# A change to a kernel

A Trainium2 kernel in Tile. Each change is traced through the code before it is run; then its result is given, and at the end why.

## The inputs

From the reference program:

~~~python
D_MODEL = 2048
BATCH = 1
SEQ = 256
DEPTH = 1
HEAD_DIM = 128
SB_HEADS = 6
SB_BLOCK = 128
DIL_GROUPS = ((128, 1), (512, 4), (2048, 16))
DIL_HEADS_PER_GROUP = 2
DIL_HEADS = DIL_HEADS_PER_GROUP * len(DIL_GROUPS)
GLA_HEADS = 4
GLA_DK = 128
GLA_DV = 256
GLA_GATE_RANK = 16
GLA_GATE_TAU = 16.0
GLA_CHUNK = 64
N_BRANCH = 3
D_FF = -(-8 * D_MODEL // (3 * 256)) * 256
N_MOD = 6
EPS = 1e-6
SB_W = SB_HEADS * HEAD_DIM
DIL_W = DIL_HEADS * HEAD_DIM
DIL_OUT_W = DIL_HEADS_PER_GROUP * HEAD_DIM
GLA_QK_W = GLA_HEADS * GLA_DK
GLA_V_W = GLA_HEADS * GLA_DV
IN_SPLITS = (SB_W, SB_W, SB_W, DIL_W, DIL_W, DIL_W, GLA_QK_W, GLA_QK_W, GLA_V_W, GLA_V_W, GLA_GATE_RANK, N_BRANCH * D_MODEL)
IN_WIDTH = sum(IN_SPLITS)
kernel_name = "hybrid_sb_dilated_gla_adaln_block"
_drawn_inputs = setup_inputs
def setup_inputs(seed: int = 0) -> dict:
    key = jax.random.key(seed)
    ks = jax.random.split(key, 20)
    L, D = DEPTH, D_MODEL
    def normal(k, shape, scale):
        return jax.random.normal(k, shape, jnp.float32) * scale
    return {
        "x": normal(ks[0], (BATCH, SEQ, D), 1.0),
        "c": normal(ks[1], (BATCH, D), 1.0),
        "w_ada": normal(ks[2], (L, D, N_MOD * D), 0.5 * D ** -0.5),
        "b_ada": normal(ks[3], (L, N_MOD * D), 0.02),
        "norm1_gain": 1.0 + normal(ks[4], (L, D), 0.02),
        "norm2_gain": 1.0 + normal(ks[5], (L, D), 0.02),
        "w_in": normal(ks[6], (L, D, IN_WIDTH), D ** -0.5),
        "sb_q_gain": 1.0 + normal(ks[7], (L, HEAD_DIM), 0.02),
        "sb_k_gain": 1.0 + normal(ks[8], (L, HEAD_DIM), 0.02),
        "dil_q_gain": 1.0 + normal(ks[9], (L, HEAD_DIM), 0.02),
        "dil_k_gain": 1.0 + normal(ks[10], (L, HEAD_DIM), 0.02),
        "w_gla_a": normal(ks[11], (L, GLA_GATE_RANK, GLA_QK_W), GLA_GATE_RANK ** -0.5),
        "b_gla_a": normal(ks[12], (L, GLA_QK_W), 0.02),
        "gla_out_gain": 1.0 + normal(ks[13], (L, GLA_DV), 0.02),
        "w_br_sb": normal(ks[14], (L, SB_W, D), SB_W ** -0.5),
        "w_br_dil": normal(ks[15], (L, DIL_OUT_W, D), DIL_OUT_W ** -0.5),
        "w_br_gla": normal(ks[16], (L, GLA_V_W, D), GLA_V_W ** -0.5),
        "w_out": normal(ks[17], (L, D, D), D ** -0.5),
        "w_ffn_in": normal(ks[18], (L, D, 2 * D_FF), D ** -0.5),
        "w_ffn_out": normal(ks[19], (L, D_FF, D), D_FF ** -0.5),
    }
def setup_inputs(seed=0):
    import zlib
    import numpy as np
    out = dict(_drawn_inputs(seed))
    spreads = {}
    factors = {'norm1_gain': 8.0,
     'norm2_gain': 8.0,
     'sb_q_gain': 28.673,
     'sb_k_gain': 30.827,
     'dil_q_gain': 8.0,
     'dil_k_gain': 8.0,
     'w_gla_a': 2.965,
     'b_gla_a': 41.957,
     'gla_out_gain': 8.0}
    for name, (base, spread) in spreads.items():
        noise = np.random.default_rng([zlib.crc32(name.encode()), seed]).standard_normal(out[name].shape)
        drawn = base * np.exp(spread * noise) if base else spread * noise
        out[name] = __import__('jax').numpy.asarray(drawn.astype(out[name].dtype))
    for name, factor in factors.items():
        out[name] = (out[name] * factor).astype(out[name].dtype)
    return out
~~~

## The kernel

This version passes the check below. Parts that the changes do not touch are left out, as marked.

~~~python
from contextlib import ExitStack, contextmanager, nullcontext
import numpy as np
import concourse.bass as bass
import concourse.tile as tile
from concourse import mybir
from concourse.masks import make_identity
from concourse._compat import with_exitstack
F32 = mybir.dt.float32
F32R = mybir.dt.float32r
U8 = mybir.dt.uint8
AF = mybir.ActivationFunctionType
ALU = mybir.AluOpType
AX = mybir.AxisListType
P = 128
T = 256
NT = T // P
D = 2048
KC = D // P
DFF = 5632
NB = 512
EPS = 1e-6
COL_A = 7680
COL_G = 7696
N_SB = 6
N_DIL = 6
N_GLA = 4
SEG_SHIFT1, SEG_SCALE1, SEG_GATE1, SEG_SHIFT2, SEG_SCALE2, SEG_GATE2 = range(6)
RATE_IN, RATE_MID, RATE_FFN = 0.8, 0.6, 0.4
DEFER = 4
AHEAD = 4000
WARM = (22, 43, 10, 3)
FIN = 13
GROUPS = ((0, 3), (3, 7), (7, 11), (11, 16))
PIECES = ((0, 3), (3, 4), (7, 4), (11, 2), (13, 3))
GLA_LEVELS = (1, 2, 4, 8, 16, 32, 64)
NFF = 11
RANK = 16
ROW_N1, ROW_N2, ROW_SBQ, ROW_SBK, ROW_DILQ, ROW_DILK, ROW_GB, ROW_GG = 16, 32, 48, 49, 50, 51, 52, 56
def shape_constants():
# ... lines 40 to 46 left out
    for window, dil in ((128, 1), (512, 4), (2048, 16)):
        ok = (delta >= 0) & (delta % dil == 0) & (delta <= window)
        dist.append(np.where(ok, delta, 1e30).astype(np.float32))
    dist = np.stack(dist, axis=1)
    masks = []
    for lv in GLA_LEVELS:
        seg = (i[:, None] // (2 * lv)) == (i[None, :] // (2 * lv))
        masks.append(seg & ((i[:, None] // lv) % 2 == 0) & ((i[None, :] // lv) % 2 == 1))
    masks.append(i[:, None] == i[None, :])
    masks = np.stack(masks, axis=1).astype(np.float32)
    return {"k_low": low, "k_causal": causal, "k_dist": dist, "k_lvl": masks}
@with_exitstack
def trunk(ctx: ExitStack, tc: tile.TileContext, I, out):
    nc = tc.nc
    const = ctx.enter_context(tc.tile_pool(name="const", bufs=1))
    slot = ctx.enter_context(tc.tile_pool(name="slot", bufs=1))
    wp = ctx.enter_context(tc.tile_pool(name="wp", bufs=4))
    sp = ctx.enter_context(tc.tile_pool(name="sp", bufs=3))
    psa = ctx.enter_context(tc.tile_pool(name="psa", bufs=4, space=bass.MemoryType.PSUM))
    psm = ctx.enter_context(tc.tile_pool(name="psm", bufs=4, space=bass.MemoryType.PSUM))
    far = ctx.enter_context(tc.tile_pool(name="far", bufs=1, space=bass.MemoryType.DRAM))
    uid = [0]
    def nm(base):
        uid[0] += 1
        return f"{base}_{uid[0]}"
    def S(tag, shape, dtype=F32):
        return slot.tile(shape, dtype, tag=tag, name=nm(tag))
    def small(shape, dtype=F32, bufs=8):
        return sp.tile(shape, dtype, tag="tiny", name=nm("tiny"), bufs=bufs)
    def scr(shape, dtype=F32):
        return sp.tile(shape, dtype, tag="scr", name=nm("scr"))
    def acc_bank(shape=None):
        return psa.tile(shape or [P, NB], F32, tag="acc", name=nm("acc"))
    def misc_bank(shape):
        return psm.tile(shape, F32, tag="misc", name=nm("misc"))
    @contextmanager
    def prio(offset=AHEAD):
        with tc.high_priority(offset=offset):
            start = tc.cur_priority
            yield
            n = tc.cur_priority - start
        tc.cur_priority += n
    state = {"rate": 0.0}
    bg = []
    after = []
    later = []
    def tick(n):
        state["due"] = state.get("due", 0.0) + n
        while state["due"] >= 1.0:
            state["due"] -= 1.0
            for work in (bg, after):
                if work and next(work[0], "end") == "end":
                    work.pop(0)
    def flush():
        while bg or after:
            tick(1)
    def load_weights(src, k0, k1, b, w=NB, spare=(), ahead=True):
        parts = []
        step = (2 * NB) // w
        with prio() if ahead else nullcontext():
            for ka in range(k0, k1, step):
                n = min(step, k1 - ka)
                raw = raw_tile(src, ka, b, n)
                i = len(spare) - (k1 - ka)
                if i >= 0:
                    hi = S(spare[i], [P, step, w], F32R)
                    lo = S(spare[i + 1], [P, step, w], F32R)
                else:
                    hi, lo = halves_room()
                with tc.issue_after(state["casts_after"]) if "casts_after" in state else nullcontext():
                    halve(hi[:, :n, :], lo[:, :n, :], raw[:, :n, :])
                parts += [(hi[:, i, :], lo[:, i, :]) for i in range(n)]
        return parts
    rooms = {"extra": (), "n": 0}
    def raw_tile(src, ka, b, n=2):
        i = rooms["n"] % (4 + len(rooms["extra"]))
        rooms["n"] += 1
        if i < 4:
            raw = wp.tile([P, 2, NB], F32, tag="raw", name=nm("raw"))
        else:
            raw = S(rooms["extra"][i - 4], [P, 2, NB])
        nc.sync.dma_start(raw[:, :n, :], src[b][:, ka : ka + n, :])
        return raw
    def halves_room():
        return [wp.tile([P, 2, NB], F32R, tag=tag, name=nm(tag), bufs=4) for tag in ("whi", "wlo")]
    def halve(hi, lo, raw):
        nc.scalar.copy(hi, raw)
        state["split"] = nc.vector.tensor_tensor(lo, raw, hi.bitcast(F32), op=ALU.subtract)
    def mm3(ps, lh, ll, rh, rl, start, stop, seeded=False):
        nc.tensor.matmul(ps, lh, rh, start=start, stop=False, skip_group_check=seeded)
        nc.tensor.matmul(ps, lh, rl, start=False, stop=False, skip_group_check=seeded)
        state["mm"] = nc.tensor.matmul(ps, ll, rh, start=False, stop=stop, skip_group_check=seeded)
    def block(pss, act, src, k0, k1, b, base=0, w=None, tiles=range(NT), go_on=False, more=False, seeded=False):
        if w is None:
            w = load_weights(src, k0, k1, b)
        for k in range(k0, k1):
            if (k - k0) % 2 == 0 and tiles[-1] == NT - 1:
                tick(state["rate"])
            if k - k0 == DEFER and later:
                with tc.issue_after(state["mm"].ins), prio():
                    later.pop()()
            wh, wl = w[k - k0]
            for t in tiles:
                h, l = act(base + k, t)
                mm3(pss[t], h, l, wh, wl, k == k0 and not go_on, k == k1 - 1 and not more, seeded)
    def split_from_psum(hi, lo, ps):
        nc.scalar.copy(hi, ps)
        nc.vector.tensor_tensor(lo, ps, hi.bitcast(F32), op=ALU.subtract)
    ident = const.tile([P, P], F32, name="ident")
    make_identity(nc, ident)
    made = next(i for i in reversed(nc.cur_bb.bb.instructions) if i.engine == mybir.EngineType.Pool)
    eps_c = const.tile([P, 3], F32, name="eps_c")
    nc.vector.memset(eps_c[:, 2:3], 1.0)
    ones_r = const.tile([P, P], F32R, name="ones_r")
    nc.vector.tensor_copy(ones_r, eps_c[:, 2:3].to_broadcast([P, P]))
    ones = ones_r.bitcast(F32)
    nc.vector.memset(eps_c[:, 0:1], EPS)
    nc.vector.memset(eps_c[:, 1:2], 1.5)
    nc.scalar.preload_act_table_set("natural_log_exp_and_others")
    first = prio(40000)
    first.__enter__()
    def by_chunk(name):
        return I[name].rearrange("o (k p) -> (o k) p", p=P)
    crow = S("H7", [P, P])
    nc.sync.dma_start(crow[0:KC, :], by_chunk("c"))
    c_ps = misc_bank([P, KC])
    c_turn = nc.tensor.transpose(c_ps, crow[:KC, :], ident[:KC, :KC])
    csil = const.tile([P, KC], F32, name="csil")
    ctmp = small([P, KC])
    nc.scalar.activation(ctmp, c_ps, AF.Exp, scale=-1.0)
    nc.vector.tensor_scalar(ctmp, ctmp, 1.0, None, op0=ALU.add)
    nc.vector.reciprocal(ctmp, ctmp)
    nc.vector.tensor_mul(csil, ctmp, c_ps)
    first.__exit__(None, None, None)
    rows = S("H6", [P, P])
    brow = S("H5", [P, P])
    vec = const.tile([P, 58], F32, name="vec")
    bada = const.tile([P, 96], F32, name="bada")
    def load_vectors():
        nc.sync.dma_start(rows[16:32, :], by_chunk("norm1_gain"))
        nc.sync.dma_start(brow[0:96, :], by_chunk("b_ada"))
        nc.sync.dma_start(rows[32:48, :], by_chunk("norm2_gain"))
        with tc.issue_after(made):
            for r, name in (
                (ROW_SBQ, "sb_q_gain"),
# ... lines 192 to 199 left out
    def turn_vectors():
        cols_ps = misc_bank([P, 64])
        nc.tensor.transpose(cols_ps[:, :58], rows[:58, :], ident[:58, :58])
        nc.scalar.copy(vec, cols_ps[:, :58])
        bada_ps = misc_bank([P, 96])
        state["row_turn"] = nc.tensor.transpose(bada_ps, brow[:96, :], ident[:96, :96])
        nc.scalar.copy(bada, bada_ps)
    def rsqrt_parts(ss, inv_n, shape):
        v = small(shape)
        nc.vector.tensor_scalar(v, ss, inv_n, EPS, op0=ALU.mult, op1=ALU.add)
        y = small(shape)
        nc.scalar.activation(y, v, AF.Ln)
        nc.scalar.activation(y, y, AF.Exp, scale=-0.5)
        z = small(shape)
        nc.vector.scalar_tensor_tensor(z, y, y, v, op0=ALU.mult, op1=ALU.mult)
        nc.vector.tensor_scalar(z, z, -0.5, 1.5, op0=ALU.mult, op1=ALU.add)
        return y, z
    def rsqrt(ss, inv_n, shape):
        v = small(shape)
        nc.vector.tensor_scalar(v, ss, inv_n, EPS, op0=ALU.mult, op1=ALU.add)
        y = small(shape)
        nc.scalar.activation(y, v, AF.Ln)
        nc.scalar.activation(y, y, AF.Exp, scale=-0.5)
        z = small(shape)
        nc.vector.tensor_mul(z, y, y)
        nc.vector.tensor_mul(z, z, v)
        nc.vector.tensor_scalar(z, z, -0.5, 1.5, op0=ALU.mult, op1=ALU.add)
        nc.vector.tensor_mul(y, y, z)
        return y
    w_ada = I["ada_rest"]
    def ada_mac(acc, raw, k):
        c = csil[:, k : k + 1]
        if k == 0:
            nc.vector.tensor_scalar(acc, raw, c, None, op0=ALU.mult)
        else:
            nc.vector.scalar_tensor_tensor(acc, raw, c, acc, op0=ALU.mult, op1=ALU.add)
    ADA_TAGS = ("T4", "T5", "OS0", "OS1", "OS2", "OD")
    mod1 = const.tile([P, 2, KC], F32, name="mod1")
    def ada_group(k0, k1, tags=ADA_TAGS, between=None):
# ... lines 239 to 242 left out
        for i in range(pieces):
# ... lines 244 to 247 left out
            for k in range(KC):
                with prio():
                    raw = S(tags[count % len(tags)], [P, 2, w])
                    nc.sync.dma_start(raw, I[f"ada_{a}_{m}"][k])
                    with tc.issue_after(state["macs_after"]) if "macs_after" in state else nullcontext():
                        ada_mac(acc, raw, k)
                count += 1
                if k < KC - 1:
                    yield
            if between is not None:
                between()
            with prio():
                c = slice(a - k0, a - k0 + m)
                sums = small([P, 2, m])
# ... lines 262 to 267 left out
    def column_sum(ps, acc):
        return nc.tensor.matmul(ps, acc, ones[:, 0:1], start=True, stop=True)
    def turned_sums(dst, acc, behind=None):
        n = dst.shape[1]
        ps = misc_bank([P, n, P])
        for i in range(n):
            with tc.issue_after(behind) if behind is not None else nullcontext():
                nc.tensor.transpose(ps[:, i, :], acc[:, i * P : (i + 1) * P], ident)
        nc.vector.reduce_sum(dst, ps, axis=AX.X)
    def finish_columns(ps, dst, seg, k0, gain_row=None):
        n = dst.shape[1]
        o = seg * KC + k0
        nc.vector.tensor_tensor(dst, ps, bada[:, o : o + n], op=ALU.add)
        if gain_row is not None:
            g = vec[:, gain_row + k0 : gain_row + k0 + n]
            state["finish"] = nc.vector.scalar_tensor_tensor(dst, dst, 1.0, g, op0=ALU.add, op1=ALU.mult)
    ring = {"tags": ("AR0", "AR1"), "n": 0}
    def araw(shape, dtype=F32):
        ring["n"] += 1
        return S(ring["tags"][ring["n"] % len(ring["tags"])], shape, dtype)
    macs = []
    def mac():
        acc, j, k, raw, done = macs.pop(0)
        with tc.issue_after(state["split"].ins):
            ada_mac(acc[j], raw, k)
        if done is not None:
            after.append(done)
    def ada_segment_steps(acc, seg, done):
        for k in range(KC):
            for j in range(2):
                while len(macs) >= len(ring["tags"]):
                    mac()
                raw = araw([P, 2 * NB])
                c0 = (seg - 2) * D + j * 2 * NB
                with prio():
                    nc.sync.dma_start(raw, w_ada[k * P : (k + 1) * P, c0 : c0 + 2 * NB])
                macs.append((acc, j, k, raw, done if (k, j) == (KC - 1, 1) else None))
                yield
    def last_macs():
        while macs:
            mac()
            yield
    xT = [S(f"T{j}", [P, 4, T]) for j in range(4)]
    xin = [S(f"A{9 + j}", [P, 2, NB]) for j in range(4)]
    def load_x():
        for t in range(NT):
            for hf in range(2):
                nc.sync.dma_start(
                    xin[2 * t + hf].rearrange("p a b -> p (a b)"),
                    I["x"][t * P : (t + 1) * P, hf * 2 * NB : (hf + 1) * 2 * NB],
                )
    def norm1():
# ... lines 320 to 335 left out
        act(z, z, AF.Identity, bias=eps_c[:, 1:2], scale=-0.5)
        diag = S("H3", [P, NT, P])
        for t in range(NT):
            act(col(r, t), col(y, t), AF.Copy, scale=col(z, t))
            act(diag[:, t, :], ident, AF.Copy, scale=col(r, t))
        for j in range(4):
            for t in range(NT):
                ps = misc_bank([P, 4, P])
                for i in range(4):
                    xs = xin[2 * t + j // 2][:, j % 2, i * P : (i + 1) * P]
                    state["turn"] = nc.tensor.matmul(ps[:, i, :], xs, diag[:, t, :], start=True, stop=True)
                state["turned"] = nc.scalar.copy(xT[j][:, :, t * P : (t + 1) * P], ps)
    def keep_warm(n):
        ps = acc_bank()
        for _ in range(n):
            state["warm"] = nc.tensor.matmul(ps, ones_r, wide, start=True, stop=True)
    wide = S("H2", [P, NB], F32R)
    nc.vector.tensor_copy(wide, ones[:, 0:1].to_broadcast([P, NB]))
    hT = ([S(f"H{j}", [P, 4, T], F32R) for j in range(4)], [S(f"H{4 + j}", [P, 4, T], F32R) for j in range(4)])
    def make_h(k, sh, sc, early=False):
        src = xT[k // 4][:, k % 4, :]
        hf = scr([P, T])
        hi = hT[0][k // 4][:, k % 4, :]
        done = nc.scalar.activation(hi, src, AF.Identity, bias=sh, scale=sc)
        state.setdefault("h_first", done)
        state["h_hi"] = done
        if early:
            nc.vector.tensor_scalar(hf, src, sc, sh, op0=ALU.mult, op1=ALU.add)
        else:
            nc.scalar.activation(hf, src, AF.Identity, bias=sh, scale=sc)
        state["h_lo"] = nc.vector.tensor_tensor(hT[1][k // 4][:, k % 4, :], hf, hi.bitcast(F32), op=ALU.subtract)
    def h_at(k, t):
        c = slice(t * P, (t + 1) * P)
        return hT[0][k // 4][:, k % 4, c], hT[1][k // 4][:, k % 4, c]
    w_in = I["w_in"]
    A = [None] * 13
# ... lines 372 to 374 left out
    LAST = len(GROUPS) - 1
    def proj_block(g, b, w=None, carry=False):
        k0, k1 = GROUPS[g]
        go_on = bool(carried)
        pss = carried.pop() if go_on else [acc_bank() for _ in range(NT)]
        seeded = g == LAST and not go_on
        if seeded:
            with prio():
                for t in range(NT):
                    nc.scalar.copy(pss[t], A[b][:, t, :])
            go_on = True
        block(pss, h_at, w_in, k0, k1, b, w=w, go_on=go_on, more=carry, seeded=seeded)
        if carry:
            carried.append(pss)
            return
        with prio():
            first = A[b] is None
            if first:
                A[b] = S(f"A{b}", [P, NT, NB])
            for t in range(NT):
                if first or seeded:
                    nc.scalar.copy(A[b][:, t, :], pss[t])
                else:
                    nc.vector.tensor_add(A[b][:, t, :], A[b][:, t, :], pss[t])
    gains = [None] * len(GROUPS)
    def h_group(g):
        k0, k1 = GROUPS[g]
        sh, sc = gains[g]
        for k in range(k0, k1):
            make_h(k, sh[:, k - k0 : k - k0 + 1], sc[:, k - k0 : k - k0 + 1], g == 0)
    early = []
    def first_group():
        k0, n = GROUPS[0]
        w = n * P
        tags = tuple(f"A{j}" for j in range(9)) + ADA_TAGS
        raws = []
        def load(ks):
            for k in ks:
                raw = S(tags[k % len(tags)], [P, 2, w])
                nc.sync.dma_start(raw, I[f"ada_{k0}_{n}"][k])
                raws.append(raw)
        load(range(0, 3))
        early.extend(load_weights(w_in, 0, 2, orders[0][0], ahead=False))
        split = state["split"]
        load_x()
        load(range(3, KC))
        with tc.issue_after(c_turn.ins):
            keep_warm(WARM[0])
        with tc.issue_after(state["warm"].ins):
            turn_vectors()
        with tc.issue_after(state["row_turn"].ins):
            keep_warm(WARM[1])
        norm1()
        with tc.issue_after(state["turn"].ins):
            keep_warm(WARM[2])
        acc = S("ada", [P, 2, w])
        for k in range(KC - 1):
            with tc.issue_after(split.ins) if k > 3 else nullcontext():
                ada_mac(acc, raws[k], k)
        sh, sc = mod1[:, 0, 0:n], mod1[:, 1, 0:n]
        chunk = lambda q: slice(q * P, (q + 1) * P)
        def last_mac(q):
            return ada_mac(acc[:, :, chunk(q)], raws[KC - 1][:, :, chunk(q)], KC - 1)
        last_mac(0)
        last_mac(1)
        behind = state["warm"]
        for q in range(n):
            if q == 0:
                sums = misc_bank([P, 2])
                for j in range(2):
                    with tc.issue_after(behind.ins):
                        behind = column_sum(sums[:, j : j + 1], acc[:, j, chunk(q)])
            else:
                ps = misc_bank([P, 2, P])
                for j in range(2):
                    with tc.issue_after(behind.ins):
                        behind = nc.tensor.transpose(ps[:, j, :], acc[:, j, chunk(q)], ident)
                sums = small([P, 2])
                with tc.issue_after(state["h_lo"].ins):
                    nc.vector.reduce_sum(sums, ps, axis=AX.X)
            finish_columns(sums[:, 0:1], sh[:, q : q + 1], SEG_SHIFT1, q)
            finish_columns(sums[:, 1:2], sc[:, q : q + 1], SEG_SCALE1, q, ROW_N1)
            if q == 0:
                with tc.issue_after(state["finish"].ins):
                    last_mac(2)
            make_h(q, sh[:, q : q + 1], sc[:, q : q + 1], True)
            if q == 0:
                with tc.issue_after(state["h_first"].ins):
                    early.extend(load_weights(w_in, 2, n, orders[0][0], ahead=False))
        with tc.issue_after(behind.ins):
            keep_warm(WARM[3])
        gains[0] = (sh, sc)
    with prio(30000):
        load_vectors()
        first_group()
        state["casts_after"] = state["h_hi"].ins
        state["macs_after"] = state["h_lo"].ins
    qg_sb = const.tile([P, 2], F32, name="qgains")
    rs = P**-0.5
    nc.vector.tensor_scalar(qg_sb[:, 0:1], vec[:, ROW_SBQ : ROW_SBQ + 1], rs, None, op0=ALU.mult)
    nc.vector.tensor_scalar(qg_sb[:, 1:2], vec[:, ROW_DILQ : ROW_DILQ + 1], rs, None, op0=ALU.mult)
    for g in range(len(GROUPS) - 1):
        nxt = ada_group(*GROUPS[g + 1])
        steps = KC * -(-(GROUPS[g + 1][1] - GROUPS[g + 1][0]) // 4)
        done = 0
        for n, b in enumerate(orders[g]):
            while done < (steps * n // (FIN - 1) if g == 0 else steps * (n + 1) // FIN) and next(nxt, "end") != "end":
                done += 1
# ... lines 483 to 504 left out
    def head(c, t):
        return A[c // 4][:, t, (c % 4) * P : (c % 4 + 1) * P]
    def head2(c):
        return A[c // 4][:, :, (c % 4) * P : (c % 4 + 1) * P]
    def heads(b):
        return A[b].rearrange("p t (h d) -> p t h d", d=P)
# ... lines 511 to 513 left out
        places, o = [], 0
# ... lines 515 to 530 left out
    def qk_turn(parts, behind=None):
        for b, h0, h1, gain in parts:
            for h in range(h0, h1, 2):
                ps = misc_bank([P, NT, 2, P])
                for t in range(NT):
                    for i in range(2):
                        with tc.issue_after(behind) if behind is not None else nullcontext():
                            nc.tensor.transpose(ps[:, t, i, :], heads(b)[:, t, h + i, :], ident)
                nc.scalar.activation(heads(b)[:, :, h : h + 2, :], ps, AF.Copy, scale=gain(h))
# ... lines 540 to 546 left out
        hi = [o[:, 0] for o in os_]
        lo = [o[:, 1] for o in os_]
        qk_turn(sb_parts, state["mm"].ins)
        both = causal.unsqueeze(1).to_broadcast([P, 2, P])
        def on_diagonal(x):
            d = x.rearrange("p (b c) -> p b c", c=P)[:, 0:3:2, :]
            nc.vector.tensor_mul(d, d, both)
# ... lines 554 to 583 left out
    def gla():
        hl = S("T6", [P, KC, 2, RANK], F32R)
        raw = scr([P, KC, RANK])
# ... lines 587 to 638 left out
        def at(x, h, t):
            return x[:, h * T + t * P : h * T + (t + 1) * P]
        def scatter_diagonal():
            for t in range(NT):
                ps = misc_bank([P, N_GLA, P])
                for h in range(N_GLA):
                    nc.tensor.matmul(ps[:, h, :], at(kT, h, t), at(qT, h, t), start=True, stop=True)
                nc.vector.copy_predicated(
                    sc_same[:, t * N_GLA : (t + 1) * N_GLA, :],
                    lvl[:, len(GLA_LEVELS), :].unsqueeze(1).to_broadcast([P, N_GLA, P]), ps
                )
# ... lines 650 to 688 left out
        def vh(h, t):
            return A[11 + h // 2][:, t, (h % 2) * T : (h % 2 + 1) * T]
        og = []
        for t in range(NT):
            o = S(f"A{9 + t}", [P, N_GLA, T])
            for h2 in range(2):
# ... lines 695 to 704 left out
                for i in range(2):
                    nc.scalar.activation(o[:, 2 * h2 + i, :], ps[:, i, :], AF.Copy, scale=r[:, i : i + 1])
            og.append(o)
        return og
    dil_q = lambda h: qg_sb[:, 1:2]
    dil_k = lambda h: vec[:, ROW_DILK : ROW_DILK + 1]
    dil_parts = ((4, 2, 4, dil_q), (5, 0, 4, dil_q), (6, 0, 4, dil_k), (7, 0, 2, dil_k))
    def dilated():
        qk_turn(dil_parts, state["mm"].ins)
        prob = [S(f"T{j}", [P, 2, W3]) for j in range(3)]
        mx = const.tile([P, NT, N_DIL], F32, name="dmax")
        sm = const.tile([P, NT, N_DIL], F32, name="dsum")
        spans = ((0, P), (P, W3))
        for h in range(N_DIL):
# ... lines 719 to 725 left out
            nmx = small([P, NT])
            for t, (a, b) in enumerate(spans):
                nc.vector.reduce_max(mx[:, t, h : h + 1], lg[:, a:b], axis=AX.X)
                nc.vector.tensor_scalar(nmx[:, t : t + 1], mx[:, t, h : h + 1], -1.0, None, op0=ALU.mult)
# ... lines 730 to 735 left out
        G = lambda x, g: x[:, :, 2 * g : 2 * g + 2]
# ... lines 737 to 739 left out
        for g in range(3):
            nc.vector.tensor_tensor(G(lse, g), G(lse, g), m2, op=ALU.subtract)
        nc.scalar.activation(lse, lse, AF.Exp)
        den = small([P, NT, 2])
# ... lines 744 to 746 left out
    def mixture_rows(prob, sm, lse, den, spans):
        G = lambda x, g: x[:, :, 2 * g : 2 * g + 2]
        coef = const.tile([P, NT, N_DIL], F32, name="dcoef")
        for g in range(3):
            nc.vector.tensor_mul(G(coef, g), G(sm, g), den)
        nc.vector.reciprocal(coef, coef)
        nc.vector.tensor_mul(coef, coef, lse)
        for h in range(N_DIL):
            p = prob[h // 2][:, h % 2, :]
            for t, (a, b) in enumerate(spans):
                nc.vector.tensor_scalar(p[:, a:b], p[:, a:b], coef[:, t, h : h + 1], None, op0=ALU.mult)
    def mixture(prob):
        oT = S("OD", [P, 2, 2, T], F32R)
        for j in range(2):
            o = misc_bank([P, T])
            for g in range(3):
# ... lines 763 to 766 left out
                for i in range(3):
                    with tc.issue_after(state["mm"].ins):
                        nc.tensor.transpose(pt[:, i * P : (i + 1) * P], p[:, i * P : (i + 1) * P], ident)
                pT = scr([P, W3])
                nc.scalar.copy(pT, pt)
                nc.tensor.matmul(o, head(cv, 0), pT[:, 0:T], start=g == 0, stop=False)
                nc.tensor.matmul(o[:, P:T], head(cv, 1), pT[:, T:W3], start=False, stop=g == 2)
# ... lines 774 to 776 left out
    def columns(seg, acc):
        for _ in range(4):
            yield
        v = const.tile([P, KC], F32, name=nm("mod2"))
        for i in range(0, KC, 4):
            turned_sums(v[:, i : i + 4], acc[:, i * P : (i + 4) * P], state["mm"].ins)
            yield
        finish_columns(v, v, seg, 0, ROW_N2 if seg == SEG_SCALE2 else None)
        mod2[seg] = v
    def rows_of(name, seg, acc):
        quarters = [a[:, c : c + NB] for a in acc for c in (0, NB)]
        for j, q in enumerate(quarters):
            br = scr([1, NB])
            nc.sync.dma_start(br, I["b_ada"][:, seg * D + j * NB : seg * D + (j + 1) * NB])
# ... lines 791 to 794 left out
        for q in quarters:
            ps = misc_bank([P, NB])
            for c in (slice(0, T), slice(T, NB)):
                hl = S("T6", [P, 2, T], F32R)
                hi, lo = hl[:, 0, :], hl[:, 1, :]
                nc.scalar.copy(hi, q[:, c])
                nc.vector.tensor_tensor(lo, q[:, c], hi.bitcast(F32), op=ALU.subtract)
                yield
                yield
                with tc.issue_after(state["mm"].ins):
                    nc.tensor.matmul(ps[:, c], ones_r, hi, start=True, stop=False)
                    nc.tensor.matmul(ps[:, c], ones_r, lo, start=False, stop=True)
            nc.scalar.copy(q, ps)
            yield
        state[name] = quarters
    def halves(acc):
        return [acc[:, : 2 * NB], acc[:, 2 * NB :]]
    def background():
        for seg in (SEG_SHIFT2, SEG_GATE1, SEG_SCALE2):
            if seg == SEG_GATE1:
                acc = [S(f"T{4 + j}", [P, 2 * NB]) for j in range(2)]
                yield from ada_segment_steps(acc, seg, rows_of("gate1", seg, acc))
            else:
                acc = S("ada", [P, D])
                yield from ada_segment_steps(halves(acc), seg, columns(seg, acc))
        yield from last_macs()
    bg.append(background())
    for b in range(0, 3):
        proj_block(LAST, b)
# ... lines 824 to 836 left out
    for j in range(2):
        pss = [acc_bank() for _ in range(NT)]
        block(pss, h_at, w_in, 0, KC, 13 + j)
        r = S(f"A{j}", [P, NT, NB])
        with prio():
            for t in range(NT):
                nc.scalar.copy(r[:, t, :], pss[t])
        rr.append(r)
        if j == 0:
            groups = dilated()
    gtags = (("A2", "A3", "A4"), ("A7", "A8", "T0"))
    gates = {}
    def gate_block(n, br):
        pss = [acc_bank() for _ in range(NT)]
        block(pss, h_at, w_in, 0, KC, 15 + 4 * br + n)
        g = S(gtags[n % 2][br], [P, NT, NB])
        with prio():
            for t in range(NT):
                if n == 0:
                    nc.scalar.copy(g[:, t, :], pss[t])
                else:
                    nc.scalar.activation(g[:, t, :], pss[t], AF.Sigmoid)
        gates[n, br] = g
# ... lines 860 to 876 left out
    for j in range(2):
        hi = S(gtag[0][j], [P, 4, T], F32R)
        lo = S(gtag[1][j], [P, 4, T], F32R)
        for t in range(NT):
# ... lines 881 to 885 left out
            for par in range(2):
                gcol = vec[:, ROW_GG + par : ROW_GG + par + 1]
                src = ps[:, par:4:2, :]
                dh = hi[:, par:4:2, t * P : (t + 1) * P]
                dl = lo[:, par:4:2, t * P : (t + 1) * P]
                nc.scalar.activation(dh, src, AF.Copy, scale=gcol)
                nc.vector.scalar_tensor_tensor(dl, src, gcol, dh.bitcast(F32), op0=ALU.mult, op1=ALU.subtract)
        ogT[0].append(hi)
        ogT[1].append(lo)
    def sb_at(k, t):
        c = slice(t * P, (t + 1) * P)
        return sb_hi[k // 2][:, k % 2, c], sb_lo[k // 2][:, k % 2, c]
    def dil_at(k, t):
        c = slice(t * P, (t + 1) * P)
        return od[:, 0, k, c], od[:, 1, k, c]
    def gla_at(k, t):
        c = slice(t * P, (t + 1) * P)
        return ogT[0][k // 4][:, k % 4, c], ogT[1][k // 4][:, k % 4, c]
    ytags = (("A9", "A10"), ("A0", "A1"), ("T1", "T2"), ("A5", "A6"))
    yT = []
    def transpose_split(src, hi, lo, t):
        ps = misc_bank([P, 4, P])
        for i in range(4):
            nc.tensor.transpose(ps[:, i, :], src[:, i * P : (i + 1) * P], ident)
        c = slice(t * P, (t + 1) * P)
        split_from_psum(hi[:, :, c], lo[:, :, c], ps)
    def y_block(n):
        y = S("T3", [P, NT, NB])
        for br, (src, kc, act) in enumerate(
            ((I["w_br_sb"], 6, sb_at), (I["w_br_dil"], 2, dil_at), (I["w_br_gla"], 8, gla_at))
        ):
            pss = [misc_bank([P, NB]) if br == 1 else acc_bank() for _ in range(NT)]
            block(pss, act, src, 0, kc, n)
            with prio():
                for t in range(NT):
                    g = gates[n, br][:, t, :]
# ... lines 922 to 926 left out
        hi = S(ytags[n][0], [P, 4, T], F32R)
        lo = S(ytags[n][1], [P, 4, T], F32R)
        def turn():
            for t in range(NT):
                transpose_split(y[:, t, :], hi, lo, t)
        later.append(turn)
        yT.append((hi, lo))
    for br in range(3):
        gate_block(1, br)
# ... lines 936 to 944 left out
    def y_at(k, t):
        c = slice(t * P, (t + 1) * P)
        return yT[k // 4][0][:, k % 4, c], yT[k // 4][1][:, k % 4, c]
# ... lines 948 to 951 left out
    x2ss = const.tile([P, NT, 4], F32, name="x2ss")
    def residual(n, t, ps):
        xr = x2[n][:, t, :]
        tmp = scr([P, NB])
        nc.vector.tensor_mul(tmp, gate1[n], ps)
        nc.vector.tensor_add(xr, xr, tmp)
        junk = scr([P, NB])
        nc.scalar.activation(junk, xr, AF.Square, accum_out=x2ss[:, t, n : n + 1])
        nc.sync.dma_start(x2_far[:, n, t], xr)
    x2_far = far.tile([P, 4, NT, NB], F32, name="x2_far")
    def norm2(t):
# ... lines 963 to 966 left out
        for j in range(KC // 4):
# ... lines 968 to 983 left out
            hi = h2[0][j][:, :, c]
            nc.scalar.copy(hi, hf)
            nc.vector.tensor_tensor(h2[1][j][:, :, c], hf, hi.bitcast(F32), op=ALU.subtract)
    for n in range(4):
        xr = S(("A2", "A3", "A4", "A8")[n], [P, NT, NB])
        nc.sync.dma_start(xr, I["x"][:, n * NB : (n + 1) * NB].rearrange("(t p) c -> p t c", p=P))
        x2.append(xr)
    for n in range(3):
        pss = [acc_bank() for _ in range(NT)]
        block(pss, y_at, I["w_out"], 0, KC, n)
        with prio():
            for t in range(NT):
                residual(n, t, pss[t])
    w = load_weights(I["w_out"], 0, KC, 3, spare=("T0", "T3", "OS0", "OS1", "OS2", "OD", "A7", "A11"))
    flush()
    sh2, sc2 = mod2[SEG_SHIFT2], mod2[SEG_SCALE2]
    h2 = ([S(f"H{j}", [P, 4, T], F32R) for j in range(4)], [S(f"H{4 + j}", [P, 4, T], F32R) for j in range(4)])
    for t in range(NT):
        ps = acc_bank()
        block({t: ps}, y_at, None, 0, KC, 0, w=w, tiles=(t,))
        with prio():
            residual(3, t, ps)
            norm2(t)
    def h2_at(k, t):
        c = slice(t * P, (t + 1) * P)
        return h2[0][k // 4][:, k % 4, c], h2[1][k // 4][:, k % 4, c]
    ftags = ["A0", "A1", "A5", "A6", "A7", "A9", "A10", "A11", "A12", "T0", "T1", "T2", "T3", "T4", "T5",
             "OS0", "OS1", "OS2", "OD", "KD", "H0", "H1"]
    w_ff = I["w_ffn_in"]
    def gate2_bg():
        acc = halves(S("ada", [P, D]))
        yield from ada_segment_steps(acc, SEG_GATE2, rows_of("gate2", SEG_GATE2, acc))
        yield from last_macs()
    state["rate"] = RATE_FFN
    ring["tags"] = ("AR0", "AR1", "KC")
    act = []
    act_sums = []
    LATE = {8: ("KC", "AR0"), 9: ("AR1", "A15")}
    def left_sums(tags, scratch, xh, xl):
        hi, lo = (S(tag, [P, 4, 2, P], F32R) for tag in tags)
        full, raw = S(scratch[0], [P, 4, T]), S(scratch[1], [P, 4, 2, P])
        nc.vector.tensor_tensor(full, xh.bitcast(F32), xl.bitcast(F32), op=ALU.add)
        (a0, a1), (b0, b1) = ([full[:, c : c + 2, t * P : (t + 1) * P] for t in range(NT)] for c in (0, 2))
        nc.vector.tensor_tensor(raw[:, 0], a1, b1, op=ALU.add)
        nc.vector.tensor_tensor(raw[:, 1], raw[:, 0], a0, op=ALU.subtract)
        nc.vector.tensor_tensor(raw[:, 2], a0, a1, op=ALU.subtract)
        nc.vector.tensor_tensor(raw[:, 3], b0, raw[:, 1], op=ALU.subtract)
        nc.scalar.copy(hi, raw)
        nc.vector.tensor_tensor(lo, raw, hi.bitcast(F32), op=ALU.subtract)
        return hi, lo
    def paired(act, sums, places, src, b0, b1, p0, p1, k1):
        (c11, c21), (c12, c22) = p0, p1
        n = len(sums)
        side, held = misc_bank([P, NB]), scr([P, NB])
        def halved(raw):
            hi, lo = halves_room()
            halve(hi, lo, raw)
            return hi, lo
        def differ(x, y, tag=None, into=None):
            d = S(tag, [P, 2, NB]) if into is None else into
            nc.vector.tensor_tensor(d, x, y, op=ALU.subtract)
            return d
        with prio():
            raws = [(raw_tile(src, 4 * g, b0), raw_tile(src, 4 * g, b1)) for g in range(n)]
            raws = [r + (raw_tile(src, 4 * g + 2, b0), raw_tile(src, 4 * g + 2, b1)) for g, r in enumerate(raws)]
            first = [halved(r[0]) for r in raws]
            t1 = [differ(r[1], r[0], p[0]) for p, r in zip(places, raws)]
            first += [halved(t) for t in t1]
            t2 = [differ(r[3], t, p[1]) for p, r, t in zip(places, raws, t1)]
            first += [halved(t) for t in t2]
            first += [halved(r[2]) for r in raws]
            first += [halved(differ(r[3], r[1], p[0])) for p, r in zip(places, raws)]
        rest = []
        for q in range(2 * n):
            g, k = q % n, 4 * n + 2 * q
            w = load_weights(src, k, k + 2, b0)
            with prio():
                rest.append((w, halved(raws[g][3] if q < n else differ(raws[g][2], t2[g], into=t2[g]))))
        def add(dst):
            with prio(2 * AHEAD):
                nc.vector.tensor_tensor(dst, c21, held, op=ALU.add)
        def times(ps, left, right, g, start=False):
            hi, lo = right
            for i in range(2):
                h, l = left(g, i)
                mm3(ps, h, l, hi[:, i, :], lo[:, i, :], start and i == 0, i == 1, seeded=True)
        def product(ps, left, start=False):
            for g in range(n):
                times(ps, left, first.pop(0), g, start and g == 0)
        total = lambda q: lambda g, i: (sums[g][0][:, q, i, :], sums[g][1][:, q, i, :])
        part = lambda c, t: lambda g, i: act(4 * g + c + i, t)
        product(c11, part(0, 0), True)
        with prio(2 * AHEAD):
            nc.scalar.copy(c21, c11)
        product(side, total(0), True)
        with prio(2 * AHEAD):
            nc.scalar.copy(held, side)
        product(c21, total(1))
        add(c12)
        product(c11, part(2, 0))
        product(c21, total(2))
        add(c22)
        for q, (w, right) in enumerate(rest):
            k = 4 * n + 2 * q
            block(p0, act, None, k, k + 2, 0, w=w, go_on=True, more=True, seeded=True)
            if q < n:
                times(c12, total(3), right, q)
            else:
                times(c21, part(2, 1), right, q - n)
        block(p0, act, src, 8 * n, k1, b0, go_on=True, seeded=True)
    for i in range(NFF):
        pg = [acc_bank() for _ in range(NT)]
        if i == 0:
            w = load_weights(w_ff, 0, KC, 0, spare=("A12", "KD", "A9", "A10", "A0", "A1", "T1", "T2"))
            for t in range(NT):
                block(pg, h2_at, None, 0, KC, 0, w=w, tiles=(t,))
            bg.append(gate2_bg())
            pu = [acc_bank() for _ in range(NT)]
        else:
            pu = [acc_bank() for _ in range(NT)]
            state["rate"] = (2 if i < 7 else 4) * RATE_FFN
            paired(h2_at, h2_sums, [("A13", "A14")], w_ff, i, NFF + i, pg, pu, KC)
            state["rate"] = 0.0
            if i in LATE:
                assert not macs
                with prio():
                    act_sums.append(left_sums(LATE[i], ("A13", "A14"), *act[i - min(LATE)]))
        sgs = []
        with prio():
            for t in range(NT):
                sg = scr([P, NB])
                nc.scalar.activation(sg, pg[t], AF.Silu)
                sgs.append(sg)
        if i == 0:
            block(pu, h2_at, w_ff, 0, KC, NFF)
            h2_sums = [left_sums(("A2", "A3"), ("A13", "A14"), h2[0][0], h2[1][0])]
            rooms["extra"] = ("A4", "A8")
        else:
            block(pu, h2_at, w_ff, 4, KC, NFF + i, go_on=True, seeded=True)
        hi = S(ftags[2 * i], [P, 4, T], F32R)
        lo = S(ftags[2 * i + 1], [P, 4, T], F32R)
        with prio():
            for t in range(NT):
                nc.vector.tensor_mul(sgs[t], sgs[t], pu[t])
        def turn(sgs=sgs, hi=hi, lo=lo):
            for t in range(NT):
                transpose_split(sgs[t], hi, lo, t)
        later.append(turn)
        act.append((hi, lo))
    rooms["extra"] = ()
    x2 = []
    for n in range(4):
        xr = S(("A2", "A3", "A4", "A8")[n], [P, NT, NB])
        nc.sync.dma_start(xr, x2_far[:, n])
        x2.append(xr)
    def act_at(k, t):
        c = slice(t * P, (t + 1) * P)
        return act[k // 4][0][:, k % 4, c], act[k // 4][1][:, k % 4, c]
    LASTK, LASTC = 4, NB // 2
    def add_out(n, t, ps, a=0, end=NB, base=0, store=True):
        tmp = scr([P, end - a])
        nc.vector.tensor_mul(tmp, gate2[n][:, a:end], ps[:, a - base : end - base])
        xr = x2[n][:, t, a:end]
        nc.vector.tensor_add(xr, xr, tmp)
        if store:
            nc.sync.dma_start(out[t * P : (t + 1) * P, n * NB + a : n * NB + end], xr)
    KF = 4 * NFF
    CUT = KF - 14
    w_fo = I["w_ffn_out"]
    K0 = 4 * len(act_sums)
    for n in range(4):
        if n % 2 == 0:
            rooms["extra"] = ("H4", "H5", "H6", "H7")
            both = [[acc_bank() for _ in range(NT)] for _ in range(2)]
            paired(act_at, act_sums, [("A13", "A14"), ("H2", "H3")], w_fo, n, n + 1, *both, KF)
        pss = both[n % 2]
        if n == 3:
            rooms["extra"] = ()
            block(pss, act_at, w_fo, K0, CUT, n, more=True, go_on=True, seeded=True)
            w = load_weights(w_fo, CUT, KF, n, spare=[f"H{j}" for j in range(2, 8)])
            block(pss, act_at, None, CUT, KF, 0, w=w, tiles=(0,), go_on=True, seeded=True)
            with prio():
                add_out(n, 0, pss[0])
            block(pss, act_at, None, CUT, KF - LASTK, 0, w=w, tiles=(1,), go_on=True, more=True, seeded=True)
            side = acc_bank()
            for cols, ps in ((slice(0, NB - LASTC), pss[1][:, : NB - LASTC]), (slice(NB - LASTC, NB), side[:, :LASTC])):
                for k in range(KF - LASTK, KF):
                    wh, wl = w[k - CUT]
                    h, l = act_at(k, 1)
                    mm3(ps, h, l, wh[:, cols], wl[:, cols], k == KF - LASTK and cols.start > 0, k == KF - 1, seeded=True)
                if cols.start == 0:
                    add_out(n, 1, pss[1], end=NB - LASTC)
                    add_out(n, 1, pss[1], NB - LASTC, store=False)
            add_out(n, 1, side, NB - LASTC, base=NB - LASTC)
        else:
            if n == 1:
                block(pss, act_at, w_fo, K0, KF, n, go_on=True, seeded=True)
            if n == 0:
                flush()
                gate2 = state["gate2"]
            with prio():
                for t in range(NT):
                    add_out(n, t, pss[t])
_INS = ["x", "c", "b_ada", "norm1_gain", "norm2_gain", "sb_q_gain", "sb_k_gain", "dil_q_gain", "dil_k_gain", "w_gla_a",
        "b_gla_a", "gla_out_gain"]
def in_blocks(w, starts):
    k = w.shape[0] // P
    return np.stack([w[:, c : c + NB].reshape(k, P, NB).transpose(1, 0, 2) for c in starts])
def laid_out(w):
    blocks = lambda a: range(0, a.shape[1], NB)
    gates = [COL_G + NB * i for i in range(12)]
    out = {"w_in": in_blocks(w["w_in"], [NB * i for i in range(15)] + gates)}
    out["in_a"] = w["w_in"][:, COL_A : COL_A + RANK].reshape(KC, P, RANK).transpose(1, 0, 2)
    for name in ("w_br_sb", "w_br_dil", "w_br_gla", "w_out", "w_ffn_in", "w_ffn_out"):
        out[name] = in_blocks(w[name], blocks(w[name]))
    ada = w["w_ada"][:, : 2 * D].reshape(KC, P, 2, KC, P)
    for a, m in PIECES:
        out[f"ada_{a}_{m}"] = ada[:, :, :, a : a + m].reshape(KC, P, 2, m * P)
    out["ada_rest"] = w["w_ada"][:, 2 * D :]
    return {name: np.ascontiguousarray(a) for name, a in out.items()}
def kernel(**inputs):
    import concourse.bacc as _bacc
    from concourse.bass_utils import run_bass_kernel_spmd as _run
    nc = _bacc.Bacc("TRN2", target_bir_lowering=False, num_devices=1, dynamic_dma_scratch_size=4096)
    arrays, aps = {}, {}
    for name in _INS:
        a = np.ascontiguousarray(inputs[name])
        if a.ndim == 3:
            a = a.reshape(a.shape[1:])
        arrays[name] = a
    arrays.update(laid_out({n: np.asarray(a).reshape(a.shape[1:]) if np.ndim(a) == 3 else np.asarray(a) for n, a in inputs.items()}))
    arrays.update(shape_constants())
    for name, a in arrays.items():
        aps[name] = nc.dram_tensor(name, a.shape, mybir.dt.from_np(a.dtype), kind="ExternalInput").ap()
    out = nc.dram_tensor("out", (T, D), F32, kind="ExternalOutput").ap()
    with tile.TileContext(nc) as tc:
        trunk(tc, aps, out)
    r = _run(nc, [arrays], core_ids=[0])
    return r.results[0]["out"].reshape(1, T, D)
~~~

## The check

Each version is built for the chip and then run in the instruction-level simulator with its race detector on. The run must end, and the outputs must be finite and agree with the reference within bounds. A version can fail by a data race, a semaphore race, a deadlock, NaN or inf, wrong values, a read of memory that it has not written, or a refusal by the build. The simulator fills memory that was never written with NaN and refuses most reads of bytes that still belong to an earlier tile. Tile gives a tile its slot at its first write; tiles of one tag take their slots in the order in which the code first writes them, while other ready work may be reordered; a deadlock over slots is found when the kernel is built.

## Change 1, to the kernel above

~~~diff
--- before.py
+++ after.py
@@ -131,7 +131,10 @@
         return [wp.tile([P, 2, NB], F32R, tag=tag, name=nm(tag), bufs=4) for tag in ("whi", "wlo")]
     def halve(hi, lo, raw):
         nc.scalar.copy(hi, raw)
-        state["split"] = nc.vector.tensor_tensor(lo, raw, hi.bitcast(F32), op=ALU.subtract)
+        state["split"] = in_order(lo, raw, hi.bitcast(F32), op=ALU.subtract)
+    def in_order(*args, **kw):
+        with tc.issue_after(state["split"].ins) if "ordered" in state else nullcontext():
+            return nc.vector.tensor_tensor(*args, **kw)
     def mm3(ps, lh, ll, rh, rl, start, stop, seeded=False):
         nc.tensor.matmul(ps, lh, rh, start=start, stop=False, skip_group_check=seeded)
         nc.tensor.matmul(ps, lh, rl, start=False, stop=False, skip_group_check=seeded)
@@ -1041,24 +1044,32 @@
             return hi, lo
         def differ(x, y, tag=None, into=None):
             d = S(tag, [P, 2, NB]) if into is None else into
-            nc.vector.tensor_tensor(d, x, y, op=ALU.subtract)
+            state["split"] = in_order(d, x, y, op=ALU.subtract)
             return d
         with prio():
-            raws = [(raw_tile(src, 4 * g, b0), raw_tile(src, 4 * g, b1)) for g in range(n)]
-            raws = [r + (raw_tile(src, 4 * g + 2, b0), raw_tile(src, 4 * g + 2, b1)) for g, r in enumerate(raws)]
+            raws = {(c, b, g): raw_tile(src, 4 * g + c, b) for c, b in ((0, b0), (0, b1), (2, b0), (2, b1)) for g in range(n)}
+            raws = [[raws[c, b, g] for c in (0, 2) for b in (b0, b1)] for g in range(n)]
+            t1 = [differ(r[1], r[0], p[0]) for p, r in zip(places, raws)]
             first = [halved(r[0]) for r in raws]
-            t1 = [differ(r[1], r[0], p[0]) for p, r in zip(places, raws)]
-            first += [halved(t) for t in t1]
-            t2 = [differ(r[3], t, p[1]) for p, r, t in zip(places, raws, t1)]
+            t2 = []
+            for p, r, t in zip(places, raws, t1):
+                first.append(halved(t))
+                t2.append(differ(r[3], t, p[1]))
             first += [halved(t) for t in t2]
-            first += [halved(r[2]) for r in raws]
-            first += [halved(differ(r[3], r[1], p[0])) for p, r in zip(places, raws)]
+            t3 = []
+            for p, r in zip(places, raws):
+                first.append(halved(r[2]))
+                t3.append(differ(r[3], r[1], p[0]))
+            first += [halved(t) for t in t3]
         rest = []
         for q in range(2 * n):
             g, k = q % n, 4 * n + 2 * q
+            if q < n:
+                with prio():
+                    differ(raws[g][2], t2[g], into=t2[g])
             w = load_weights(src, k, k + 2, b0)
             with prio():
-                rest.append((w, halved(raws[g][3] if q < n else differ(raws[g][2], t2[g], into=t2[g]))))
+                rest.append((w, halved(raws[g][3] if q < n else t2[g])))
         def add(dst):
             with prio(2 * AHEAD):
                 nc.vector.tensor_tensor(dst, c21, held, op=ALU.add)
@@ -1118,6 +1129,7 @@
             block(pu, h2_at, w_ff, 0, KC, NFF)
             h2_sums = [left_sums(("A2", "A3"), ("A13", "A14"), h2[0][0], h2[1][0])]
             rooms["extra"] = ("A4", "A8")
+            state["ordered"] = True
         else:
             block(pu, h2_at, w_ff, 4, KC, NFF + i, go_on=True, seeded=True)
         hi = S(ftags[2 * i], [P, 4, T], F32R)
@@ -1130,10 +1142,9 @@
                 transpose_split(sgs[t], hi, lo, t)
         later.append(turn)
         act.append((hi, lo))
-    rooms["extra"] = ()
     x2 = []
     for n in range(4):
-        xr = S(("A2", "A3", "A4", "A8")[n], [P, NT, NB])
+        xr = S(f"H{4 + n}", [P, NT, NB])
         nc.sync.dma_start(xr, x2_far[:, n])
         x2.append(xr)
     def act_at(k, t):
@@ -1153,14 +1164,14 @@
     K0 = 4 * len(act_sums)
     for n in range(4):
         if n % 2 == 0:
-            rooms["extra"] = ("H4", "H5", "H6", "H7")
+            rooms["extra"] = ("A4", "A8", "H2", "H3")[: 2 + n]
             both = [[acc_bank() for _ in range(NT)] for _ in range(2)]
-            paired(act_at, act_sums, [("A13", "A14"), ("H2", "H3")], w_fo, n, n + 1, *both, KF)
+            paired(act_at, act_sums, [("A13", "A14"), ("A2", "A3")], w_fo, n, n + 1, *both, KF)
         pss = both[n % 2]
         if n == 3:
             rooms["extra"] = ()
             block(pss, act_at, w_fo, K0, CUT, n, more=True, go_on=True, seeded=True)
-            w = load_weights(w_fo, CUT, KF, n, spare=[f"H{j}" for j in range(2, 8)])
+            w = load_weights(w_fo, CUT, KF, n, spare=("H2", "H3", "H4", "H5", "A2", "A3"))
             block(pss, act_at, None, CUT, KF, 0, w=w, tiles=(0,), go_on=True, seeded=True)
             with prio():
                 add_out(n, 0, pss[0])
@@ -1181,9 +1192,16 @@
             if n == 0:
                 flush()
                 gate2 = state["gate2"]
+                with prio():
+                    for t in range(NT):
+                        add_out(n, t, pss[t])
+                continue
+            kept = S("H4", [P, NT, NB])
             with prio():
                 for t in range(NT):
-                    add_out(n, t, pss[t])
+                    nc.scalar.copy(kept[:, t, :], pss[t])
+            for t in range(NT):
+                add_out(n, t, kept[:, t, :])
 _INS = ["x", "c", "b_ada", "norm1_gain", "norm2_gain", "sb_q_gain", "sb_k_gain", "dil_q_gain", "dil_k_gain", "w_gla_a",
         "b_gla_a", "gla_out_gain"]
 def in_blocks(w, starts):
~~~

### Trace

1. The diff, hunk by hunk:
   - `halve` now issues its subtract through `in_order`, which adds a Vector-only order edge behind `state["split"]` once `"ordered"` is set.
   - `differ` does the same and becomes the new `state["split"]`.
   - In `paired`, the raw loads are reordered, t1 moves ahead of the r0 halves, and t2/t3 are interleaved with halves. The in-place `differ(..., into=t2[g])` moves from trips q >= n to trips q < n.
   - `"ordered"` is set at i == 0, after `h2_sums`.
   - `rooms["extra"] = ()` after the FFN loop goes. The second `x2` moves from A2/A3/A4/A8 to H4..H7.
   - Extra raw slots in the output loop become A4, A8 (n=0) and A4, A8, H2, H3 (n=2). The second place becomes ("A2","A3").
   - The n=3 spares become H2, H3, H4, H5, A2, A3.
   - n=0 ends with `continue`. n=1 and n=2 copy PSUM into `kept` (tag H4) and call `add_out` on that.

2. Names in `in_order`. `state["split"]` is set by every `halve`, and `first_group` already reads it, so it exists long before `state["ordered"] = True`. The mac code already takes `.ins` of the same return value. `halve` calls `in_order` only after the enclosing function has bound it. Inside `load_weights` the call of `halve` also stands within an `issue_after` on `casts_after`, a Scalar instruction, while that key is in `state`. Each block adds edges only for its own engine, so the subtract takes none from that one. All edges point to code-earlier instructions.

3. Values in `paired`, n=2. The dict is filled as (0,b0,g0), (0,b0,g1), (0,b1,g0), (0,b1,g1), (2,b0,g0), (2,b0,g1), (2,b1,g0), (2,b1,g1). The list gives r = [(0,b0), (0,b1), (2,b0), (2,b1)] for each g, the old order. `first` becomes r0[0], r0[1], t1[0], t1[1], t2[0], t2[1], r2[0], r2[1], t3[0], t3[1], the same ten as before, and `first.pop(0)` pairs them with the same left factors. `rest` for q=0,1 gets r3[g]; for q=2,3 it gets t2[g], by then r2 - t2. The early in-place write comes after `halved(t)` has read t2, and nothing else reads the old t2. The values are unchanged.

4. Do eight raws fit the ring of six at n=0? Call them raw1..raw8, with raw1 at ring position p. raw7 and raw8 fall on p and p+1, the positions of raw1 and raw2, that is r0[0] and r0[1]. r0[g] is read by `differ(r[1], r[0], p[0])` and `halved(r[0])`. Neither needs raw7 or raw8, which are r3. The first reader of raw7 is t2[0], after t1[0], t1[1], both r0 halves and halve t1[0] in the chain. So the two loads wait only for work that can proceed. This holds for any p: a position under 4 takes a "raw" buffer and the others A4 or A8, and the later raw always follows an earlier one whose readers are complete.

5. The next loads at n=0:
   - q=0: raw9 takes p+2 (r1[0], freed by t3[0]).
   - q=1: raw10 takes p+3 (r1[1], freed by t3[1]).
   - q=2: raw11 takes p+4, r2[0]. Its last read is now `differ(raws[g][2], ...)` in q=0, ahead of this load.
   - q=3: raw12 takes p+5, r2[1], freed by the q=1 differ.
   - The final block's raw13 takes p, r3[0], freed by its halve in q=0.

   Under the old placement, r2[0] would have been freed only after the q=2 load, behind raw11's own halve in a chained order. The moved line is what closes this. With n=1 (FFN, i >= 1) there are four raws and raw5, raw6 take p+4, p+5; raw7 takes r0's place. That closes too. At n=2 the ring has eight positions for eight raws.

6. Can the Vector chain cross the four whi/wlo slots? Halve j needs the matmuls on halve j-4. There are ten `first` halves: the 5th (t2[0]) needs r0[0] consumed by `product(c11, part(0, 0), True)`, and the 7th needs t1[0] consumed by `product(side, total(0), True)`. The consumption order is `first` 0..9, then per q the w pair followed by `right`, the same as the halving order. The products' left factors, `act_sums` or `h2_sums` and the plain `act` or `h2` tiles, are code-earlier and outside the chain. No matmul on halve j-4 needs a Vector operation from halve j or later, so no cycle arises.

7. Tags for t1 and t3: A13 takes t1[0] then t3[0], and A2 takes t1[1] then t3[1]. The t1 readers are its halve and t2, both before t3 in the chain. The t2 tiles sit in A14 and A3 until the q >= n halves. A2 and A3 previously held `h2_sums`, last used by `paired` at i=10, which is earlier. The scratch use of A13/A14 in `left_sums` at i=8,9 lies between paired calls.

8. Macs: `mac` issues after `state["split"].ins`. Inside the blocks of `paired` that is the last rest halve, as before, or a later `load_weights` halve. No halving matmul waits for a mac. Tick rates and counts are untouched, so `assert not macs` sees the same count.

9. x2 in H4..H7. These tags last held `h2[1][0..3]`, read up to the i=10 blocks; the loads follow in code and wait for that release. H0/H1 are reused by act[10], not by x2. H2/H3 are free of h2 by n=2. Shapes [P,2,512] and [P,4,256] in fp32 are both 4096 bytes, so no tag grows.

10. `kept`. At n=1, S("H4") needs x2[0] released: `add_out(0)` reads it and stores it by DMA, all code-earlier. `add_out(1)` reads kept, `gate2[1]` and x2[1] in H5. At n=2, a new H4 tile waits for those reads, then `add_out(2)` uses x2[2] in H6. n=3 uses x2[3] in H7. Both PSUM halves are copied before reading, and Scalar may read PSUM by the Trainium skill's PSUM page. The multiply then has two SBUF inputs starting at partition 0, the same quadrant.

11. Do `add_out(1)`'s low-priority scratch tiles block n=2? Its `tmp` tiles use the "scr" tag with three buffers, and `held` of the n=2 `paired` comes later in that tag. The temporaries need only kept and gate2, already final after `flush()`, and die in the following add. `held` waits, then proceeds. `side = acc_bank()` at n=3 needs a bank of n=2's p0, released by the kept copies.

12. Spares at n=3: 14 chunks in seven steps. `len(spare) - (k1 - ka)` is -8, -6, -4, -2, 0, 2, 4. Four pairs come from whi/wlo, then (H2,H3), (H4,H5), (A2,A3). H2/H3 were n=2 raws, already halved. H4 waits for kept of n=2, H5 for the n=1 store, A2/A3 for the n=2 differences. None depends on the n=3 weights. x2[3] in H7 is not a spare.

13. Left-out lines include parts of `rows_of`, whose final quarters feed gate2; the diff does not touch them.

14. Weighing: no fault was found. The riskiest access is raw7/raw8 entering a six-place ring under a forced Vector order. It closes through t1 and the r0 halves preceding t2, with the moved `differ(raws[g][2], t2[g], into=t2[g])` freeing raw11's place. The forecast is that the version builds, ends and agrees with the reference.

Verdict before the run: it passes the check (chance of passing: 85 in 100).

### Result

The version passed the check. It also gave the right result on a Trainium2 chip.

## Why change 1 passed

A near version deadlocked:

~~~text
DeadlockException: Deadlock detected!
Tile A8_2513_11682 (needed by I-11683, InstDMACopy from kernel.py::128) is waiting for a slot of tag 'A8' of pool 'slot' (bufs=1); all of that tag's slots are held by A8_2473_11602.
Tile H2_2689_12707 (needed by I-12708, InstDMACopy from kernel.py::128) is waiting for a slot of tag 'H2' of pool 'slot' (bufs=1); all of that tag's slots are held by H2_2637_12465.
Tile H3_2692_12713 (needed by I-12714, InstDMACopy from kernel.py::128) is waiting for a slot of tag 'H3' of pool 'slot' (bufs=1); all of that tag's slots are held by H3_2638_12467.
[cut]
~~~

From that version to this one:

~~~diff
--- before.py
+++ after.py
@@ -1048,6 +1048,6 @@
             return d
         with prio():
-            raws = [(raw_tile(src, 4 * g, b0), raw_tile(src, 4 * g, b1)) for g in range(n)]
-            raws = [r + (raw_tile(src, 4 * g + 2, b0), raw_tile(src, 4 * g + 2, b1)) for g, r in enumerate(raws)]
+            raws = {(c, b, g): raw_tile(src, 4 * g + c, b) for c, b in ((0, b0), (0, b1), (2, b0), (2, b1)) for g in range(n)}
+            raws = [[raws[c, b, g] for c in (0, 2) for b in (b0, b1)] for g in range(n)]
             t1 = [differ(r[1], r[0], p[0]) for p, r in zip(places, raws)]
             first = [halved(r[0]) for r in raws]
@@ -1065,7 +1065,10 @@
         for q in range(2 * n):
             g, k = q % n, 4 * n + 2 * q
+            if q < n:
+                with prio():
+                    differ(raws[g][2], t2[g], into=t2[g])
             w = load_weights(src, k, k + 2, b0)
             with prio():
-                rest.append((w, halved(raws[g][3] if q < n else differ(raws[g][2], t2[g], into=t2[g]))))
+                rest.append((w, halved(raws[g][3] if q < n else t2[g])))
         def add(dst):
             with prio(2 * AHEAD):
~~~

The tightest place is the n=0 `paired` call: eight raws, then more loads, share four "raw" buffers plus A4 and A8, while `in_order` fixes the Vector order.

In the near version, `differ(raws[g][2], t2[g], into=t2[g])` ran at q >= n, after that trip's `load_weights`. At q=2 the load takes the slot of r2[0]. Its halve comes before the differ that releases r2[0], so the load waits on its own successor.

The message fits. A8_2513 comes 40 names after A8_2473. From the fifth raw, which is r2[0], there follow 3 raws, 26 names for differences and halves, two trips of 5 and the next raw: 3 + 26 + 10 + 1 = 40. The waiter is the q=2 load. H2 and H3 are 52 and 54 names apart. These are n=2 loads 14 and 15 behind raws 6 and 7, likely knock-on.

The new lines under `if q < n:` release r2 first. The rule comes from the code and the message: a one-slot tile must be released by work that the waiting load does not precede.

The new `raws` order puts raw7 and raw8 behind r0[0] and r0[1]. By ring position the old order put raw8 behind r1[0]; since A8 held raw5, both were of tag "raw", whose four buffers are one pool, so raw8 could also take the slot of r0[1]. No printed line of the message shows that pair, and that order alone was not run.

The trace in hindsight. Step 5 decided it: the moved differ frees r2[0] before the q=2 load, and the near message's 40-name gap confirms that pair. Step 4's ring order and step 6's whi/wlo chain also recount correctly. The pass settles that the build finds no slot cycle over raws, `kept` and the n=3 spares; the stated chip result covers values there. Step 13 noted left-out lines in `rows_of`, and nothing rested on them.

To carry over. When an engine's order is pinned with `issue_after` over a ring of reused slots, take each load that reuses a slot and check that the slot's last reader does not stand behind that load's own consumer in the pinned chain.
